# A change to a kernel

A Trainium2 kernel in Tile. Each change is traced through the code before it is run; then its result is given, and at the end why.

## The inputs

From the reference program:

~~~python
D_MODEL = 1024
BATCH = 1
SEQ = 256
DEPTH = 2
GRID_W = 64
CTX_LEN = 256
CHUNK = 128
EPS = 1e-6
ROPE_THETA = 10000.0
N_MOD = 9
A_WIDTH = D_MODEL // 2
A_GROUPS = 8
A_GROUP_DIM = A_WIDTH // A_GROUPS
ATT_HEADS = 8
ATT_KV_HEADS = 2
ATT_GROUP = ATT_HEADS // ATT_KV_HEADS
ATT_HEAD_DIM = (D_MODEL // 2) // ATT_HEADS
ATT_Q = ATT_HEADS * ATT_HEAD_DIM
ATT_KV = ATT_KV_HEADS * ATT_HEAD_DIM
EVEN_IN = 2 * A_WIDTH + ATT_Q + 2 * ATT_KV
EVEN_CAT = A_WIDTH + ATT_Q
ML_HEADS = 8
ML_QK_DIM = (D_MODEL // 2) // ML_HEADS
ML_V_DIM = D_MODEL // ML_HEADS
ML_QK = ML_HEADS * ML_QK_DIM
ML_V = ML_HEADS * ML_V_DIM
CONV_WIDTH = 3
ODD_IN = 2 * ML_QK + 2 * ML_V + 4 * ML_HEADS
FFN_HIDDEN = ((8 * D_MODEL // 3 + 127) // 128) * 128
N_EVEN = (DEPTH + 1) // 2
N_ODD = DEPTH // 2
kernel_name = "hybrid_gmlp_gqa_mlstm_dit_trunk"
_drawn_inputs = setup_inputs
def setup_inputs(seed: int = 0) -> dict:
    key = jax.random.key(seed)
    ks = jax.random.split(key, 24)
    def nrm(k, shape, scale=1.0):
        return jax.random.normal(k, shape, jnp.float32) * scale
    d, f = D_MODEL, FFN_HIDDEN
    gi = nrm(ks[18], (N_ODD, 2, ML_HEADS), 0.1)
    gf = jnp.linspace(3.0, 6.0, ML_HEADS, dtype=jnp.float32) + nrm(ks[19], (N_ODD, 2, ML_HEADS), 0.1)
    ml_gate_b = jnp.stack([gi[:, 0], gf[:, 0], gi[:, 1], gf[:, 1]], axis=1).reshape(N_ODD, 4 * ML_HEADS)
    return {
        "x": nrm(ks[0], (BATCH, SEQ, d)),
        "c": nrm(ks[1], (BATCH, d)),
        "ctx": nrm(ks[2], (BATCH, CTX_LEN, d)),
        "c_ctx": nrm(ks[3], (d,)),
        "mod_w": nrm(ks[4], (DEPTH, d, N_MOD * d), 0.5 * d ** -0.5),
        "mod_b": nrm(ks[5], (DEPTH, N_MOD * d), 0.1),
        "norm_g": 1.0 + nrm(ks[6], (DEPTH, 3, d), 0.1),
        "ffn_w13": nrm(ks[7], (DEPTH, 2, d, 2 * f), d ** -0.5),
        "ffn_w2": nrm(ks[8], (DEPTH, 2, f, d), f ** -0.5),
        "ab_w_in": nrm(ks[9], (N_EVEN, d, EVEN_IN), d ** -0.5),
        "ab_gate_norm_g": 1.0 + nrm(ks[10], (N_EVEN, A_WIDTH), 0.1),
        "ab_spatial_w": nrm(ks[11], (N_EVEN, A_GROUPS, CHUNK, CHUNK), CHUNK ** -0.5),
        "ab_spatial_b": 1.0 + nrm(ks[12], (N_EVEN, A_GROUPS, CHUNK), 0.1),
        "ab_q_norm_g": 1.0 + nrm(ks[13], (N_EVEN, ATT_HEAD_DIM), 0.1),
        "ab_k_norm_g": 1.0 + nrm(ks[14], (N_EVEN, ATT_HEAD_DIM), 0.1),
        "ab_w_out": nrm(ks[15], (N_EVEN, EVEN_CAT, d), EVEN_CAT ** -0.5),
        "ml_w_in": nrm(ks[16], (N_ODD, d, ODD_IN), d ** -0.5),
        "ml_conv_w": nrm(ks[17], (N_ODD, CONV_WIDTH, 2 * ML_QK), CONV_WIDTH ** -0.5),
        "ml_gate_b": ml_gate_b,
        "ml_out_norm_g": 1.0 + nrm(ks[20], (N_ODD, ML_V), 0.1),
        "ml_w_out": nrm(ks[21], (N_ODD, ML_V, d), ML_V ** -0.5),
        "final_norm_g": 1.0 + nrm(ks[22], (d,), 0.1),
    }
def setup_inputs(seed=0):
    import zlib
    import numpy as np
    out = dict(_drawn_inputs(seed))
    spreads = {}
    factors = {'ab_gate_norm_g': 3.298,
     'ab_spatial_b': 3.44,
     'ab_q_norm_g': 8.0,
     'ab_k_norm_g': 8.0,
     'ml_out_norm_g': 3.347}
    for name, (base, spread) in spreads.items():
        noise = np.random.default_rng([zlib.crc32(name.encode()), seed]).standard_normal(out[name].shape)
        drawn = base * np.exp(spread * noise) if base else spread * noise
        out[name] = jnp.asarray(drawn.astype(out[name].dtype))
    for name, factor in factors.items():
        out[name] = (out[name] * factor).astype(out[name].dtype)
    return out
~~~

## The kernel

This version passes the check below. Parts that the changes do not touch are left out, as marked.

~~~python
from contextlib import ExitStack
import concourse.bass as bass
import concourse.tile as tile
from concourse import mybir
from concourse.masks import make_identity
from concourse._compat import with_exitstack
F32 = mybir.dt.float32
F32R = mybir.dt.float32r
AF = mybir.ActivationFunctionType
ALU = mybir.AluOpType
AX = mybir.AxisListType
PSUM = bass.MemoryType.PSUM
P = 128
D = 1024
KD = D // P
T = 512
HT = 256
FH = 2816
KF = FH // P
EPS = 1e-6
HD = 64
LEAD = 60
FINK = 15
RAWPOKES = (8, 16)
OGS = {6: 2, 7: 2, 8: 2, 9: 0}
OGN = 1
POKES = (1, 3)
# ... lines 28 to 55 left out
):
# ... lines 57 to 61 left out
    const = ctx.enter_context(tc.tile_pool(name="const", bufs=1))
    zp = ctx.enter_context(tc.tile_pool(name="zp", bufs=1))
    rawp = ctx.enter_context(tc.tile_pool(name="rawp", bufs=4))
    whp = ctx.enter_context(tc.tile_pool(name="whp", bufs=4))
    tmp = ctx.enter_context(tc.tile_pool(name="tmp", bufs=2))
    mm = ctx.enter_context(tc.tile_pool(name="mm", bufs=4, space=PSUM))
    aux = ctx.enter_context(tc.tile_pool(name="aux", bufs=4, space=PSUM))
    def bank(name="ps"):
        return mm.tile([P, 512], F32, tag="mm", name=name)
    def abank(name="pa"):
        return aux.tile([P, 512], F32, tag="aux", name=name)
    def wraw(src, k0, nk, c0, ncol, p=None):
        raw = (p or rawp).tile([P, 2048], F32, tag="raw", name="raw", bufs=7 if p else 4)
        v = raw[:, : nk * ncol].rearrange("p (k c) -> p k c", c=ncol)
        nc.sync.dma_start(
            out=v,
            in_=src[k0 * P : (k0 + nk) * P, c0 : c0 + ncol].rearrange("(k p) c -> p k c", p=P),
        )
        return v
    def wsplit(view, a, b):
        hi_t = whp.tile([P, 1024], F32R, tag="whi", name="whi")
        lo_t = whp.tile([P, 1024], F32R, tag="wlo", name="wlo")
        hi = hi_t[:, : a * b].rearrange("p (a b) -> p a b", b=b)
        lo = lo_t[:, : a * b].rearrange("p (a b) -> p a b", b=b)
        act.copy(hi, view)
        dve.tensor_tensor(lo, view, hi.bitcast(F32), op=ALU.subtract)
        return hi, lo
    def mm3(ps, ah, al, bh, bl, start, stop):
        pe.matmul(ps, ah, bh, start=start, stop=False)
        pe.matmul(ps, ah, bl, start=False, stop=False)
        pe.matmul(ps, al, bh, start=False, stop=stop)
    def tr(out_ps, in_sb, n=P):
        pe.transpose(out_ps, in_sb, ident[:n, :n])
    def rstd_of(dst, src, scale):
        n = dst.shape[-1]
        dve.tensor_scalar(dst, src, scale, EPS, op0=ALU.mult, op1=ALU.add)
        pool.tensor_tensor(dst, dst, mhalf[: dst.shape[0], :n], op=ALU.pow)
    ident = const.tile([P, P], F32, name="ident")
    make_identity(nc, ident)
    ones = const.tile([P, P], F32, name="ones")
    dve.memset(ones, 1.0)
    mhalf = const.tile([P, 16], F32, name="mhalf")
    dve.memset(mhalf, -0.5)
    xstack = ctx.enter_context(ExitStack())
    xin = xstack.enter_context(tc.tile_pool(name="xin", bufs=4))
    xts = []
    for t in range(4):
        src = x[0] if t < 2 else cx[0]
        xt = xin.tile([P, D], F32, tag="xt", name="xt")
        nc.sync.dma_start(out=xt, in_=src[(t % 2) * P : (t % 2 + 1) * P, :])
        xts.append(xt)
    rows = tmp.tile([100, P], F32, tag="rows", name="rows", bufs=1)
# ... lines 114 to 118 left out
    nc.sync.dma_start(out=rows[96:100], in_=gate_g[0].rearrange("(r p) -> r p", p=P))
    cols_ps = abank("cols_ps")
    tr(cols_ps[:, :100], rows, 100)
    cols = const.tile([P, 100], F32, name="cols")
    dve.tensor_copy(cols, cols_ps[:, :100])
    s_st = const.tile([P, KD, 32], F32, name="s_st")
# ... lines 125 to 131 left out
    modb = const.tile([P, 2, 72], F32, name="modb")
    for l in range(2):
        br = xin.tile([72, P], F32, tag="brows", name="brows", bufs=2)
        nc.sync.dma_start(out=br, in_=mod_b[l].rearrange("(r p) -> r p", p=P))
        bp = abank("modb_ps")
        tr(bp[:, :72], br, 72)
        dve.tensor_copy(modb[:, l], bp[:, :72])
    modT = [const.tile([P, 72, 2], F32, name=f"modT{l}") for l in range(2)]
    def mod_load(l, r, p=None):
        return wraw(mod_w[l], 0, KD, r * 256, 256, p)
    def mod_round(l, r, raw):
        ps = abank("mod_ps")
        for i in range(4):
            for j in range(4):
# ... lines 146 to 154 left out
        sb = tmp.tile([P, P], F32, tag="mod_sb", name="mod_sb", bufs=1)
        act.copy(sb, ps[:, :P])
        pt = abank("modT_ps")
        tr(pt[:, :P], sb)
        part = tmp.tile([P, 2, 2], F32, tag="mod_part", name="mod_part")
        pv = pt[:, :P].rearrange("p (k b c) -> p k b c", k=2, b=2)[:, :, :, 0:2]
        bb = modb[:, l, 2 * r : 2 * r + 2].unsqueeze(2).to_broadcast([P, 2, 2])
        dve.tensor_tensor(part, pv[:, 0], bb, op=ALU.add)
        dve.tensor_tensor(modT[l][:, 2 * r : 2 * r + 2, :], pv[:, 1], part, op=ALU.add)
    filler = []
    current = [None]
    turn = [None]
    hidp = [None]
    def mod_round_dve(l, r, hp):
        acc = hp.tile([P, 2, 512], F32, tag="mod_acc", name="mod_acc", bufs=1)
        for kh in range(2):
            raw = wraw(mod_w[l], 4 * kh, 4, r * 512, 512)
            for k in range(4):
                for v in range(2):
                    s1 = s_st[:, 4 * kh + k, v : v + 1]
                    if kh == 0 and k == 0:
                        dve.tensor_scalar(acc[:, v], raw[:, k], s1, None, op0=ALU.mult)
                    else:
                        dve.scalar_tensor_tensor(acc[:, v], raw[:, k], s1, acc[:, v], op0=ALU.mult, op1=ALU.add)
                yield
        ps = abank("mod_ps")
        for j in range(4):
            v, hf = j // 2, j % 2
            pe.matmul(
                ps[32 * j : 32 * (j + 1), :256],
                ones[:, 0:32],
                acc[:, v, hf * 256 : (hf + 1) * 256],
                start=True,
                stop=True,
                tile_position=(0, 32 * j),
            )
        sb = tmp.tile([P, T], F32, tag="sil", name="mod_sb2", bufs=3)
        act.copy(sb[:, :256], ps[:, :256])
        pt = abank("modT_ps")
        for b in range(2):
            tr(pt[:, b * P : (b + 1) * P], sb[:, b * P : (b + 1) * P])
        dve.tensor_tensor(
            modT[l][:, 4 * r : 4 * r + 4, :].rearrange("p (h b) v -> p h b v", h=2),
            pt[:, :256].rearrange("p (b v h c) -> p h b v c", b=2, v=2, h=2)[:, :, :, :, 0],
            modb[:, l, 4 * r : 4 * r + 4].rearrange("p (h b) -> p h b", h=2).unsqueeze(3).to_broadcast([P, 2, 2, 2]),
            op=ALU.add,
        )
    def fill(n=1, more=True):
        for _ in range(n):
            while True:
                if current[0] is None:
                    if not filler:
                        return
                    turn[0] = filler.pop(0)
                    current[0] = mod_round_dve(*turn[0], hidp[0])
                with tc.high_priority(offset=LEAD):
                    done = next(current[0], "end") == "end"
                if done:
                    current[0] = None
                    if n == 1 and not more:
                        return
                    continue
                break
    def mvec(l, v):
        while current[0] is not None or filler:
            nxt_round = turn[0] if current[0] is not None else filler[0]
            if nxt_round > (l, v * 2 + 1):
                break
            fill(1)
        return modT[l][:, v * 8 : (v + 1) * 8, :]
    def new_z(n=T):
        return tuple(zp.tile([P, KD, T + 2], F32R, tag=tag, name=tag)[:, :, :n] for tag in ("zhi", "zlo"))
    def stats_from(acc, half):
        part, last = acc["sum"], acc["last"][half]
        st = abank("st_ps")
        for t in range(2):
            c0 = half * HT + t * P
            pe.matmul(st[:, t : t + 1], part[:, c0 : c0 + P], ones[:, 0:1], start=True, stop=False)
            pe.matmul(st[:, t : t + 1], last[:, t * P : (t + 1) * P], ones[:, 0:1], start=False, stop=True)
        return st[:, 0:2]
    pend = []
    def poke():
        if pend:
            pend.pop(0)()
    def settle():
        while pend:
            poke()
    def rstd(ssq):
        rs = tmp.tile([P, 2], F32, tag="rs", name="rs")
        rstd_of(rs, ssq, 1.0 / D)
        return rs
    def spread(rs):
        bc = abank("bc_ps")
        for t in range(2):
            dg = tmp.tile([P, P], F32, tag="diag", name="diag")
            dve.tensor_scalar(dg, ident, rs[:, t : t + 1], None, op0=ALU.mult)
            pe.matmul(bc[:, t * P : (t + 1) * P], ones, dg, start=True, stop=True)
        return bc
    def norm_z(l, i, half, bc, A, ks, z):
        B = mvec(l, 3 * i)
        sl = slice(half * HT, (half + 1) * HT)
        for k in ks:
            t = tmp.tile([P, HT], F32, tag="nt", name="nt", bufs=3)
# ... lines 258 to 261 left out
            dve.scalar_tensor_tensor(
# ... lines 263 to 265 left out
                z[0][:, k, sl].bitcast(F32),
                op0=ALU.add,
                op1=ALU.subtract,
            )
    def norm_A(A, l, i, ks):
        n = ks.stop - ks.start
        dve.scalar_tensor_tensor(
            A[:, ks],
            mvec(l, 3 * i + 1)[:, ks],
            1.0,
            ng[:, l, i, ks].unsqueeze(2).to_broadcast([P, n, 2]),
            op0=ALU.add,
            op1=ALU.mult,
        )
    def new_A(l, i):
        A = tmp.tile([P, KD, 2], F32, tag="normA", name="normA")
        norm_A(A, l, i, slice(0, KD))
        return A
    def resid(acc, d, ps, c0, n, gate):
        for half in range(2):
            a, b = max(c0, half * HT), min(c0 + n, (half + 1) * HT)
            if a >= b:
                continue
            dve.scalar_tensor_tensor(
                hT[:, d, a:b],
                ps[:, a - c0 : b - c0],
                gate[:, d, half : half + 1],
                hT[:, d, a:b],
                op0=ALU.mult,
                op1=ALU.add,
            )
        part = acc["sum"]
        if d == 0:
            act.activation(part[:, c0 : c0 + n], hT[:, d, c0 : c0 + n], AF.Square)
        elif d < KD - 1:
            sq = tmp.tile([P, T], F32, tag="sil", name="sq", bufs=3)
            act.activation(sq[:, :n], hT[:, d, c0 : c0 + n], AF.Square)
            dve.tensor_tensor(part[:, c0 : c0 + n], part[:, c0 : c0 + n], sq[:, :n], op=ALU.add)
        else:
            sq = tmp.tile([P, HT], F32, tag="sil", name="sqlast", bufs=3)
            act.activation(sq[:, :n], hT[:, d, c0 : c0 + n], AF.Square)
            acc["last"][c0 // HT] = sq
    def new_acc():
        return {"sum": tmp.tile([P, T], F32, tag="acc", name="acc", bufs=1), "last": {}}
    class Next:
        def __init__(self, l, i, halves=2):
            self.l, self.i, self.halves = l, i, halves
            self.z = None
        def prep(self):
            if self.z is None:
                self.z = new_z(T if self.halves == 2 else T + 2)
                self.A = new_A(self.l, self.i)
        def feature(self, d):
            if self.halves == 2:
                return
            if self.z is None:
                self.prep()
                B = mvec(self.l, 3 * self.i)[:, :, 0:1].to_broadcast([P, KD, 2])
# ... lines 324 to 327 left out
            t = tmp.tile([P, HT], F32, tag="nt", name="nt", bufs=3)
# ... lines 329 to 331 left out
        def half(self, acc, half):
# ... lines 333 to 336 left out
            def stats():
                got["rs"] = rstd(stats_from(acc, half))
            def scale():
                bc = spread(got["rs"])
                if self.halves == 1:
                    self.bc = hidp[0].tile([P, HT], F32, name="bcs")
                    act.copy(self.bc, bc[:, :HT])
                norm_z(self.l, self.i, half, bc, self.A, range(KD), self.z)
            pend.extend([stats, scale])
    class Final:
        def __init__(self):
            self.hg = None
            self.ps = {}
        def feature(self, d):
            if self.hg is None:
                self.hg = zp.tile([P, KD, T + 2], F32, tag="zhi", name="hg")
                self.ot = zp.tile([P, KD, T + 2], F32, tag="zlo", name="ot")
            dve.tensor_scalar(self.hg[:, d, :HT], hT[:, d, :HT], fing[:, d : d + 1], None, op0=ALU.mult)
        def turn(self, hf):
            for t in range(2):
                pt = abank("out_ps")
                for j in range(4):
                    tr(pt[:, j * P : (j + 1) * P], self.hg[:, hf * 4 + j, t * P : (t + 1) * P])
                self.ps[hf, t] = pt
        def finish(self, acc):
            rs = rstd(stats_from(acc, 0))
            self.turn(1)
            for hf in range(2):
                for t in range(2):
                    o = self.ot[:, hf * 2 + t, :512]
                    if t == 0:
                        act.activation(o, self.ps[hf, t], AF.Copy, scale=rs[:, t : t + 1])
                    else:
                        dve.tensor_scalar(o, self.ps[hf, t], rs[:, t : t + 1], None, op0=ALU.mult)
                    nc.sync.dma_start(out=out[0, t * P : (t + 1) * P, hf * 512 : (hf + 1) * 512], in_=o)
    def ffn(l, i, z, N, parts, nxt, fill13=0, fill2=0, first=None, raw=None, final=None):
        acc = new_acc()
        nf = [0.0]
        def tick(n):
            nf[0] += n
            while nf[0] >= 1.0:
                nf[0] -= 1.0
                fill(1)
        with tc.tile_pool(name=f"hid{l}{i}", bufs=1) as hp:
            hidp[0] = hp
            hh = hp.tile([P, KF, N], F32R, name="hh")
            hl = hp.tile([P, KF, N], F32R, name="hl")
            def hidden(f, pg, pu):
                sil = tmp.tile([P, T], F32, tag="sil", name="sil", bufs=3)
                act.activation(sil[:, :N], pg[:, :N], AF.Silu)
                dve.tensor_tensor(sil[:, :N], sil[:, :N], pu[:, :N], op=ALU.mult)
                act.copy(hh[:, f], sil[:, :N])
                dve.tensor_tensor(hl[:, f], sil[:, :N], hh[:, f].bitcast(F32), op=ALU.subtract)
            def hidden_raw(f, pg, pu):
                col = hp.tile([P, 2], F32, tag="col", name="col", bufs=2)
                gu = hp.tile([P, 2, HT], F32, tag="gu", name="gu", bufs=2)
                for n, ps in enumerate((pg, pu)):
                    dve.tensor_copy(col[:, n : n + 1], ps[:, HT : HT + 1])
                    dve.tensor_tensor(gu[:, n], ps[:, :HT], raw.bc, op=ALU.mult)
                sil = tmp.tile([P, T], F32, tag="sil", name="sil", bufs=3)
                act.activation(sil[:, :HT], gu[:, 0], AF.Silu, bias=col[:, 0:1])
                dve.scalar_tensor_tensor(sil[:, :HT], gu[:, 1], col[:, 1:2], sil[:, :HT], op0=ALU.add, op1=ALU.mult)
                act.copy(hh[:, f], sil[:, :HT])
                dve.tensor_tensor(hl[:, f], sil[:, :HT], hh[:, f].bitcast(F32), op=ALU.subtract)
            for cc in range(KF // 2):
                if cc == 0 and first is not None:
                    for j in range(2):
                        hidden(j, first[0][2 * j], first[0][2 * j + 1])
                    continue
                if cc == 1 and first is not None:
                    rg, ru = first[1]
                    hidden(2, first[0][4], first[0][5])
                else:
                    rg = wraw(w13[l, i], 0, KD, cc * 256, 256)
                    ru = wraw(w13[l, i], 0, KD, FH + cc * 256, 256)
                if cc == 0:
                    ws = [wsplit(r[:, :, j * P : (j + 1) * P], KD, P) for j in range(2) for r in (rg, ru)]
                    pss = [bank() for _ in range(4)]
                    if raw is not None:
                        order = [(a, k) for k in range(6) for a in (0, 1)]
                        order += [(a, k) for a in (0, 1) for k in (6, 7)]
# ... lines 418 to 428 left out
                    for n, (c0, c1) in enumerate(parts):
# ... lines 430 to 434 left out
                        for a, k in order:
                            if a == 0 and k in POKES:
                                poke()
                            mm3(
# ... lines 439 to 443 left out
                else:
                    for j in range(2):
                        if cc == 1 and j == 0 and first is not None:
                            continue
                        pss = []
                        for r in (rg, ru):
                            wh, wl = wsplit(r[:, :, j * P : (j + 1) * P], KD, P)
                            ps = abank("ps") if raw is not None and cc == 1 else bank()
                            for k in range(KD):
                                mm3(ps[:, :N], wh[:, k], wl[:, k], z[0][:, k, :N], z[1][:, k, :N], k == 0, k == KD - 1)
                            pss.append(ps)
                        hidden(cc * 2 + j, *pss)
                        tick(fill13)
            gate = tmp.tile([P, KD, 2], F32, tag="gate", name="gate")
            dve.tensor_scalar(gate, mvec(l, 2 + 6 * i), 0.5, None, op0=ALU.mult)
            for dp in range(KD // 2):
                last = dp == KD // 2 - 1
                for half, (c0, c1) in enumerate([(0, HT), (HT, T)] if last and N == T else [(0, N)]):
                    pss = [bank() for _ in range(2)]
                    for k0, nk in ((0, 8), (8, 7), (15, 7)):
                        if final is not None and last and k0 == FINK:
                            final.turn(0)
                        r = wraw(w2[l, i], k0, nk, dp * 256, 256)
                        for j in range(2):
                            wh, wl = wsplit(r[:, :, j * P : (j + 1) * P], nk, P)
                            for k in range(nk):
                                kk = k0 + k
                                if half == 1 and j == 0 and kk in (2, 6):
                                    poke()
                                mm3(
                                    pss[j][:, c0:c1], wh[:, k], wl[:, k],
                                    hh[:, kk, c0:c1], hl[:, kk, c0:c1], kk == 0, kk == KF - 1,
                                )
                        if not last:
                            tick(fill2)
                        elif half == 0 and k0 == 0:
                            while current[0] is not None:
                                fill(1, more=False)
                    for j in range(2):
                        resid(acc, dp * 2 + j, pss[j][:, c0:c1], c0, c1 - c0, gate)
                        if final is not None:
                            final.feature(dp * 2 + j)
                    if last and nxt is not None:
                        nxt.half(acc, half)
            if final is not None:
                final.finish(acc)
    def fm_weights(src, c0):
        r = wraw(src, 0, KD, c0, 256)
        return [wsplit(r[:, :, j * P : (j + 1) * P], KD, P) for j in range(2)]
    def fm_body(ws, z, N, consume, between=None):
        for j in range(2):
            wh, wl = ws[j]
            ps = bank()
            for k in range(KD):
                mm3(ps[:, :N], wh[:, k], wl[:, k], z[0][:, k, :N], z[1][:, k, :N], k == 0, k == KD - 1)
                if k == 3 and N == T:
                    yield
                if k == 3 and between is not None:
                    between()
            consume(j, ps[:, :N])
            yield
    def tm_weights(src, c0):
        r = wraw(src, 0, KD, c0, 256)
        return [wsplit(r[:, 4 * s : 4 * s + 4, :], 4, 256) for s in range(2)]
    def tm_tile(ws, t, z, consume, between=None):
        ps = bank()
        o = ps[:, :256]
        sl = slice(t * P, (t + 1) * P)
        for k in range(KD):
            wh, wl = ws[k // 4]
            if between is not None and k == 4:
                between()
            zh, zl = z[0][:, k, sl], z[1][:, k, sl]
# ... lines 517 to 520 left out
    def tm_body(ws, z, consume):
        for t in range(4):
            tm_tile(ws, t, z, consume)
            yield
    def stream(chunks):
        ws = chunks[0][0]()
        for n, (_, body) in enumerate(chunks):
            here = ws
            if n + 1 < len(chunks):
                ws = chunks[n + 1][0]()
            yield from body(here)
    def out_proj(load, korder, zh, zl, N, gate, nxt):
        acc = new_acc()
        for q in range(2):
# ... lines 535 to 538 left out
            for half, (c0, c1) in enumerate([(0, HT), (HT, T)] if N == T else [(0, N)]):
                pss = {}
                ko = (6 if N == T else 6) if q == 0 and half == 0 else 0
                def step(a, k):
                    if a not in pss:
                        pss[a] = (bank if a < 2 or N < T or ko == 0 else abank)()[:, : c1 - c0]
                    mm3(
                        pss[a], ws[a][0][:, k], ws[a][1][:, k],
                        zh[:, k, c0:c1], zl[:, k, c0:c1], k == korder[0], k == korder[-1],
                    )
# ... lines 549 to 555 left out
                for a in range(4):
                    for kn, k in enumerate(korder[ko:]):
                        if half == 1 and a == 0 and kn in (2, 6):
                            poke()
                        step(a, k)
                    resid(acc, q * 4 + a, pss[a], c0, c1 - c0, gate)
                    if q == 1:
                        for d in (a, 4 + a):
                            nxt.feature(d)
                if q == 1:
                    nxt.half(acc, half)
    def even_mixer(l, z, em, nxt):
        W = ab_w_in[0]
        rt = em.tile([P, 2, 2, HD], F32, name="rt")
        nc.sync.dma_start(out=rt, in_=rope_t.rearrange("(t p) a d -> p t a d", p=P))
        gb = em.tile([P, 2, HD], F32, name="gb")
        nc.sync.dma_start(out=gb[:, 0, :], in_=q_g[0].partition_broadcast(P))
        nc.sync.dma_start(out=gb[:, 1, :], in_=k_g[0].partition_broadcast(P))
        tabC = em.tile([P, 2, 2, HD], F32, name="tabC")
        tabS = em.tile([P, 2, 2, HD], F32, name="tabS")
# ... lines 576 to 583 left out
        kst = em.tile([P, 2, 2, T], F32R, name="kst")
        qst = {}
        lo64, hi64 = slice(0, 64), slice(64, 128)
        va = em.tile([P, 4, P], F32, name="va")
        cath = em.tile([P, KD, T], F32R, name="cath")
        catl = em.tile([P, KD, T], F32R, name="catl")
        qs = [em.tile([P, 512], F32, tag="qs", name=f"qs{t}", bufs=4) for t in range(4)]
        rsq = em.tile([P, 4, 8], F32, name="rsq")
        def ssq_rstd(ps, nh, dst, scale):
            n = nh * HD
            sq = em.tile([P, 256], F32, tag="qsq", name="qsq", bufs=2)
            act.activation(sq[:, :n], ps, AF.Square)
            dve.tensor_reduce(dst, sq[:, :n].rearrange("p (h d) -> p h d", d=HD), axis=AX.X, op=ALU.add)
            k = 1.0 / (scale * scale)
            dve.tensor_scalar(dst, dst, k / HD, k * EPS, op0=ALU.mult, op1=ALU.add)
            pool.tensor_tensor(dst, dst, mhalf[:, :nh], op=ALU.pow)
        def rope_g(t, ps, nh, which, dst):
# ... lines 601 to 605 left out
            s3 = tmp.tile([P, HT], F32, tag="nt", name="qs3", bufs=3)
# ... lines 607 to 618 left out
        def use_q(w):
            def f(t, ps):
                rope_g(t, ps, 4, 0, qs[t].rearrange("p (i w d) -> p i w d", w=2, d=HD)[:, :, w])
                ssq_rstd(ps, 4, rsq[:, t, 4 * w : 4 * w + 4], 0.125)
            return f
        def q_transpose(t):
            qst[t] = em.tile([P, 4, 2, P], F32R, tag="qst", name="qst", bufs=2)
            pt = abank("qT_ps")
            for p in range(4):
                tr(pt[:, p * P : (p + 1) * P], qs[t][:, p * P : (p + 1) * P])
            p3 = pt.rearrange("p (j t) -> p j t", j=4)
            for w in range(2):
                own, other = (lo64, hi64) if w == 0 else (hi64, lo64)
                act.copy(qst[t][own, :, w], p3[own])
                dve.tensor_tensor(qst[t][other, :, w], p3[own], qst[t][own, :, w].bitcast(F32), op=ALU.subtract)
        def k_transpose(t):
            pt = abank("kT_ps")
            for w in range(2):
                tr(pt[:, w * P : (w + 1) * P], kss[t][:, w * P : (w + 1) * P])
            sl = slice(t * P, (t + 1) * P)
            p3 = pt[:, : 2 * P].rearrange("p (w t) -> p w t", w=2)
            act.copy(kst[:, :, 0, sl], p3)
            dve.tensor_tensor(kst[:, :, 1, sl], p3, kst[:, :, 0, sl].bitcast(F32), op=ALU.subtract)
        def use_kv(t, ps):
            act.copy(va[:, t], ps[:, P : 2 * P])
            ks = em.tile([P, 2 * P], F32, tag="ks", name="ks", bufs=3)
            kt = tmp.tile([P, HT], F32, tag="nt", name="kt", bufs=3)[:, :P]
            rs = em.tile([P, 8], F32, tag="qrs", name="krs", bufs=3)
# ... lines 647 to 677 left out
        bbc = em.tile([P, 4, P], F32, name="bbc")
# ... lines 679 to 683 left out
        wsT = em.tile([P, 8, P], F32, name="wsT")
        for g2 in range(2):
            wr = tmp.tile([P, T], F32, tag="sil", name="wr", bufs=3).rearrange("p (g s) -> p g s", g=4)
# ... lines 687 to 691 left out
        vn = [em.tile([P, 512], F32, tag="qs", name=f"vn{t}", bufs=4) for t in range(4)]
        us = {}
        def gelu2(dst, ps, n):
            w = tmp.tile([P, T], F32, tag="sil", name="gl", bufs=3)[:, :n]
            act.activation(w, ps, AF.Square)
            pool.tensor_scalar(w, w, 0.044715, 1.0, op0=ALU.mult, op1=ALU.add)
            dve.tensor_tensor(w, w, ps, op=ALU.mult)
            act.activation(w, w, AF.Tanh, scale=0.7978845608028654)
            dve.scalar_tensor_tensor(dst, w, 1.0, ps, op0=ALU.add, op1=ALU.mult)
        def use_v(cv):
            def f(t, ps):
                vt = em.tile([P, 256], F32, tag="vt", name="vt", bufs=2)
                gelu2(vt, ps, 256)
                sq = em.tile([P, 256], F32, tag="qsq", name="vsq", bufs=2)
                act.activation(sq, vt, AF.Square)
                rs = em.tile([P, 8], F32, tag="qrs", name="vrs", bufs=3)
# ... lines 708 to 717 left out
        def gate_pair(i):
# ... lines 719 to 729 left out
            at = tmp.tile([P, T], F32, tag="sil", name="at", bufs=3)
# ... lines 731 to 741 left out
        def v_part(cv):
            return (lambda: tm_weights(W, 512 + cv * 256)) if cv else (lambda: wv0), lambda ws: tm_body(ws, z, use_v(cv))
        def u_part(cv):
            us[cv] = em.tile([P, 2, T], F32, tag="u", name="u", bufs=1)
            def use_u(j, ps):
                gelu2(us[cv][:, j], ps, T)
                gate_pair(2 * cv + j)
            return (lambda: fm_weights(W, cv * 256)), lambda ws: fm_body(ws, z, T, use_u)
        def gmlp():
            return stream([v_part(0), u_part(0), v_part(1), u_part(1)])
        units = [(t, p) for t in range(4) for p in range(4)]
        st = {}
        def keys(t):
            return (0, 4) if t < 2 else (2, 2)
        def att_score(n):
# ... lines 757 to 771 left out
            mx = em.tile([P, 2], F32, tag="mx", name="mx", bufs=3)
            sm = em.tile([P, 2], F32, tag="sm", name="sm", bufs=3)
            prs = []
            for w in range(2):
# ... lines 776 to 778 left out
                pr = em.tile([P, 512], F32, tag="pr", name="pr", bufs=4)
# ... lines 780 to 787 left out
        def att_transpose(n):
            t, p = units[n]
            nkt = keys(t)[1]
            nk = nkt * P
            for w in range(2):
                pt = bank("prT_ps")
                for kt in range(nkt):
                    tr(pt[:, kt * P : (kt + 1) * P], st[n][w][:, kt * P : (kt + 1) * P])
                pT = em.tile([P, 512], F32, tag="pT", name="pT", bufs=3)
                act.copy(pT[:, :nk], pt[:, :nk])
                st[n][w] = pT
# ... lines 799 to 826 left out
        def wout(dp):
            raw = rawp.tile([P, 2048], F32, tag="raw", name="raw")
            v = raw.rearrange("p (k c) -> p k c", c=256)
            cs = slice(dp * 256, (dp + 1) * 256)
            nc.sync.dma_start(out=v[:, 0:4], in_=ab_w_out[0, 0:512, cs].rearrange("(k p) c -> p k c", p=P))
            for w in range(2):
                nc.sync.dma_start(
                    out=v[64 * w : 64 * w + 64, 4:8],
                    in_=ab_w_out[0, 512 + 256 * w : 768 + 256 * w, cs].rearrange("(k p) c -> p k c", p=64),
                )
            return v
# ... lines 838 to 852 left out
    def odd_mixer(l, z, om, nxt):
        W = ml_w_in[0]
        VW = ML_V + 2
        def conv_silu(j, ps, N, dst):
            y = om.tile([P, T], F32, tag="gt", name="cy", bufs=7)
            act.activation(y[:, :N], ps, AF.Copy, scale=convw[:, 1, j : j + 1])
            y3 = y[:, :N].rearrange("p (s t) -> p s t", t=HT)
            p3 = ps.rearrange("p (s t) -> p s t", t=HT)
            dve.scalar_tensor_tensor(
                y3[:, :, 1:HT], p3[:, :, 0 : HT - 1], convw[:, 0, j : j + 1], y3[:, :, 1:HT], op0=ALU.mult, op1=ALU.add
            )
            dve.scalar_tensor_tensor(
                y3[:, :, 0 : HT - 1], p3[:, :, 1:HT], convw[:, 2, j : j + 1], y3[:, :, 0 : HT - 1], op0=ALU.mult, op1=ALU.add
            )
            act.activation(dst, y[:, :N], AF.Silu)
        qT = om.tile([P, 4, HT], F32, name="qT")
# ... lines 869 to 874 left out
        gw = rawp.tile([P, 2048], F32, tag="raw", name="gw")
        gwv = gw[:, :1024].rearrange("p (k c) -> p k c", c=P)
        pool.memset(gwv, 0.0)
        gbias = om.tile([P, 1], F32, name="gbias")
        pool.memset(gbias, 0.0)
        for gi, r0 in ((0, 0), (2, 32), (1, 64), (3, 96)):
# ... lines 881 to 891 left out
        G = om.tile([P, T], F32, tag="gt", name="G", bufs=7)
        act.activation(G, gps, AF.Identity, bias=gbias)
        selp = om.tile([P, 2, 8, 64], F32R, name="selp")
        selh = om.tile([P, 64], F32R, name="selh")
# ... lines 896 to 901 left out
        mask = om.tile([P, 2, P], F32, name="mask")
# ... lines 903 to 906 left out
        ab = om.tile([P, T], F32, tag="gt", name="ab", bufs=7)
        dve.scalar_tensor_tensor(ab[fr], G[fr], -1.0, G[fr], op0=ALU.mult, op1=ALU.max)
        act.activation(ab[fr], ab[fr], AF.Exp, scale=-1.0)
        uu = om.tile([P, T], F32, tag="gt", name="uu", bufs=7)
        dve.tensor_scalar(uu[fr], ab[fr], 1.0, None, op0=ALU.add)
        ln = om.tile([P, T], F32, tag="gt", name="ln", bufs=7)
# ... lines 913 to 916 left out
        LI = om.tile([64, T], F32, tag="gt", name="LI", bufs=7)
        LF = om.tile([64, T], F32, tag="gt", name="LF", bufs=7)
        def reorder(dst, src, rd, rs):
            for s in range(2):
                o = dst[rd : rd + 32, s * HT : (s + 1) * HT]
                a, b = (1 - s) * HT, (2 - s) * HT
                if rd % 64 == 0:
                    dve.tensor_copy(o, src[rs : rs + 32, a:b])
                else:
                    dve.tensor_copy(o, src[rs : rs + 32, a:b][:, ::-1])
# ... lines 927 to 930 left out
        bcum = om.tile([64, T], F32, tag="gt", name="bcum", bufs=7)
# ... lines 932 to 936 left out
        M = om.tile([64, T], F32, tag="gt", name="M", bufs=7)
        mst = om.tile([64, 4], F32, name="mst")
# ... lines 939 to 947 left out
        NM = om.tile([64, T], F32, tag="gt", name="NM", bufs=7)
        dve.tensor_scalar(NM, M, -1.0, None, op0=ALU.mult)
        aN = om.tile([64, 2], F32, name="aN")
        ep = om.tile([64, T], F32, tag="gt", name="ep", bufs=7)
        aj = om.tile([64, HT], F32, name="aj")
# ... lines 953 to 960 left out
        fl = om.tile([64, HT], F32, name="fl")
        dve.tensor_tensor(fl, NM[:, HT:T], bcum[:, HT:T], op=ALU.subtract)
        act.activation(fl, fl, AF.Exp)
        pk = om.tile([P, T], F32, tag="gt", name="pk", bufs=7)
# ... lines 965 to 968 left out
        pkl = om.tile([64, 3, HT], F32, name="pkl")
# ... lines 970 to 972 left out
        nms = om.tile([P, 2, HT], F32R, name="nms")
        act.copy(nms[0:64], pkl[:, 1:3])
        dve.tensor_tensor(nms[64:128], pkl[:, 1:3], nms[0:64].bitcast(F32), op=ALU.subtract)
        def sel(d, p):
            return selp[:, d, 2 * p : 2 * p + 2, :].rearrange("r h c -> r (h c)")
        tokc = om.tile([P, 4, P], F32, name="tokc")
        tokf = om.tile([P, 2, 64], F32, name="tokf")
        adec = om.tile([P, 8, 2], F32, name="adec")
        ogT = om.tile([P, 8], F32, name="ogT")
        og = tmp.tile([8, P], F32, tag="rows", name="og", bufs=1)
# ... lines 983 to 999 left out
        kT = om.tile([P, 4, T], F32, name="kT")
        def k_part(ck):
            return (lambda: fm_weights(W, 512 + ck * 256)), lambda ws: fm_body(
                ws, z, T, lambda j, ps: conv_silu(4 + ck * 2 + j, ps, T, kT[:, ck * 2 + j])
            )
        vs, sgs = {}, {}
        def v_part(p):
            def body(ws):
                vs[p] = om.tile([P, 4, 2, VW], F32, tag="v", name="v", bufs=2)
                pool.memset(vs[p][:, :, :, ML_V:VW], 1.0)
                return tm_body(
                    ws, z, lambda t, ps: act.copy(vs[p][:, t, :, 0:ML_V], ps.rearrange("p (h e) -> p h e", e=ML_V))
                )
            return (lambda: tm_weights(W, 1024 + p * 256)), body
        def o_part(p):
            def body(ws):
                sgs[p] = om.tile([P, 2, HT], F32, tag="sg", name="sg", bufs=4)
                def use_o(j, ps):
                    act.activation(sgs[p][:, j], ps, AF.Sigmoid)
                    dve.tensor_scalar(sgs[p][:, j], sgs[p][:, j], ogT[:, 2 * p + j : 2 * p + j + 1], None, op0=ALU.mult)
                return fm_body(ws, z, HT, use_o)
            return (lambda: fm_weights(W, 2048 + p * 256)), body
        def kvo():
            return stream([k_part(0), k_part(1), v_part(0)] + [o_part(p) for p in range(4)] + [v_part(p) for p in range(1, 4)])
        seq = ((2, 3, 0), (3, 2, 1))
        Cs, qas = {}, {}
        def states(p):
# ... lines 1027 to 1029 left out
            ek = om.tile([P, 6, P], F32, tag="ek", name="ek", bufs=2)
# ... lines 1031 to 1040 left out
            C = om.tile([P, 2, 2, VW], F32, tag="Cst", name="Cst", bufs=2)
# ... lines 1042 to 1064 left out
            qas[p] = om.tile([P, 2, HT], F32, tag="qa", name="qa", bufs=2)
# ... lines 1066 to 1073 left out
        rh = om.tile([P, 8, HT], F32R, name="rh")
        rl = om.tile([P, 8, HT], F32R, name="rl")
        wts, hss = {}, {}
        def weights(h):
# ... lines 1078 to 1092 left out
            wt = om.tile([P, 512], F32, tag="gt", name="wt", bufs=7)
# ... lines 1094 to 1105 left out
        def combine(h):
            p, w = h // 2, h % 2
            hp = slice(64 * w, 64 * w + 64)
            hs = om.tile([P, 2, ML_V], F32, tag="hs", name="hs", bufs=3)
            ss = om.tile([P, 2], F32, tag="ss", name="ss", bufs=3)
            for t in range(2):
# ... lines 1112 to 1121 left out
                dn = om.tile([P, 2], F32, tag="dn", name="dn", bufs=4)
# ... lines 1123 to 1128 left out
                sq = om.tile([P, ML_V], F32, tag="osq", name="osq", bufs=1)
# ... lines 1130 to 1134 left out
        def readout(h):
            pt = abank("hT_ps")
            for t in range(2):
                tr(pt[:, t * P : (t + 1) * P], hss[h][:, t])
            rr = om.tile([P, HT], F32, tag="gt", name="rr", bufs=7)
            dve.tensor_tensor(rr, pt[:, :HT], sgs[h // 2][:, h % 2], op=ALU.mult)
            act.copy(rh[:, h], rr)
            dve.tensor_tensor(rl[:, h], rr, rh[:, h].bitcast(F32), op=ALU.subtract)
        g = kvo()
        def run(n):
            for _ in range(n):
                next(g, None)
# ... lines 1147 to 1152 left out
        run(4)
        og_ = out_proj(lambda dp: wraw(ml_w_out[0], 0, KD, dp * 256, 256), list(range(KD)), rh, rl, HT, mvec(l, 5), nxt)
        for h in range(8):
            if h < 7 and h % 2 == 0:
                weights(h + 1)
            run(1)
            if h < 6:
                run(1)
            if h % 2 == 1 and h < 7:
                states(h // 2 + 1)
                weights(h + 1)
            combine(h)
            for _ in range(OGS.get(h, 0)):
                next(og_)
            if h > 0:
                readout(h - 1)
        for _ in range(OGS[8]):
            next(og_)
        readout(7)
        for _ in range(OGS[9]):
            next(og_)
        for _ in og_:
            pass
    hT = const.tile([P, KD, T], F32, name="hT")
    stat = const.tile([P, 4], F32, name="stat")
    pre = [(v * 4 + g) for g in range(4) for v in (1, 0)]
    raws = {}
    for t in range(4):
        xt = xts[t]
        sq = xin.tile([P, D], F32, tag="raw", name="sq", bufs=7)
# ... lines 1183 to 1193 left out
    A = tmp.tile([P, KD, 2], F32, tag="normA", name="normA")
    bcs = []
    for half in range(2):
        b = xin.tile([P, HT], F32, tag="bc", name="bc", bufs=2)
# ... lines 1198 to 1201 left out
    wraws = [rawp.tile([P, 2048], F32, tag="raw", name="raw0", bufs=4).rearrange("p (k c) -> p k c", c=256) for _ in wcol]
    first = [bank() for _ in range(4)] + [abank() for _ in range(2)]
    wsp = []
    for a in range(6):
        wp, nb = (whp, 4) if a < 4 else (xin, 2)
        wsp.append(
            [
                wp.tile([P, 1024], F32R, tag=tg, name=tg, bufs=nb).rearrange("p (k c) -> p k c", c=P)
# ... lines 1210 to 1212 left out
    def load_w(i, ks, cs):
        nc.sync.dma_start(
            out=wraws[i][:, ks, cs],
            in_=w13[0, 0][ks.start * P : ks.stop * P, wcol[i] + cs.start : wcol[i] + cs.stop].rearrange("(k p) c -> p k c", p=P),
        )
    def step(a, k):
        mm3(first[a], wsp[a][0][:, k], wsp[a][1][:, k], z[0][:, k], z[1][:, k], k == 0, k == KD - 1)
    def mod_part(g):
        mods = [(v * 4 + g, mod_load(0, v * 4 + g, xin)) for v in (1, 0)]
        ks = slice(2 * g, 2 * g + 2)
        for i in range(4):
            load_w(i, ks, slice(0, P if i >= 2 else 256))
        for r, raw in mods:
            mod_round(0, r, raw)
# ... lines 1227 to 1241 left out
    for i in (2, 3):
        load_w(i, slice(0, KD), slice(P, 256))
    first = (first, wraws[2:])
    xstack.close()
    HALVES = [(0, HT), (HT, T)]
    filler.extend([(0, r) for r in range(4, 18)] + [(1, r) for r in range(18)])
    nxt = Next(0, 1)
    ffn(0, 0, z, T, [(0, T)], nxt, fill13=3.5, fill2=4, first=first)
    z = nxt.z
    nxt = Next(0, 2)
    with tc.tile_pool(name="em", bufs=1) as em:
        even_mixer(0, z, em, nxt)
    z = nxt.z
    nxt = Next(1, 0)
    ffn(0, 1, z, T, HALVES, nxt, fill13=3, fill2=3.5)
    z = nxt.z
    nxt = Next(1, 1)
    ffn(1, 0, z, T, HALVES, nxt, fill13=3, fill2=3.5)
    z = nxt.z
    nxt = Next(1, 2, 1)
    with tc.tile_pool(name="om", bufs=1) as om:
        odd_mixer(1, z, om, nxt)
    ffn(1, 1, nxt.z, HT, [(0, HT)], None, raw=nxt, final=Final())
ML_V = 128
def _rope_tables():
    import numpy as np
    axis = HD // 2
    inv = (10000.0 ** (-np.arange(0, axis, 2, dtype=np.float32) / np.float32(axis))).astype(np.float32)
    tok = np.arange(HT)
    row, col = (tok // 64).astype(np.float32), (tok % 64).astype(np.float32)
    ar, ac = row[:, None] * inv, col[:, None] * inv
    tab = np.zeros((HT, 2, HD), np.float32)
    tab[:, 0] = np.concatenate([np.cos(ar), np.cos(ar), np.cos(ac), np.cos(ac)], axis=1)
    tab[:, 1] = np.concatenate([-np.sin(ar), np.sin(ar), -np.sin(ac), np.sin(ac)], axis=1)
    return tab
_INS = [
# ... lines 1278 to 1281 left out
_OUTS = [((1, 256, 1024), "float32")]
def kernel(**inputs):
# ... lines 1284 to 1292 left out
    for name, a in vals.items():
        arrays[f"in_{name}_dram"] = a
        args.append(nc.dram_tensor(f"in_{name}_dram", a.shape, _mybir.dt.from_np(a.dtype), kind="ExternalInput").ap())
    for i, (shape, dtype) in enumerate(_OUTS):
        dt = _mybir.dt.from_np(_np.dtype(dtype))
        args.append(nc.dram_tensor(f"out_{i}_dram", shape, dt, kind="ExternalOutput").ap())
# ... lines 1299 to 1303 left out
~~~

## The check

Each version is built for the chip and then run in the instruction-level simulator with its race detector on. The run must end, and the outputs must be finite and agree with the reference within bounds. A version can fail by a data race, a semaphore race, a deadlock, NaN or inf, wrong values, a read of memory that it has not written, or a refusal by the build. The simulator fills memory that was never written with NaN and refuses most reads of bytes that still belong to an earlier tile. Tile gives a tile its slot at its first write; tiles of one tag take their slots in the order in which the code first writes them, while other ready work may be reordered; a deadlock over slots is found when the kernel is built.

## Change 1, to the kernel above

~~~diff
--- before.py
+++ after.py
@@ -20,6 +20,14 @@
 EPS = 1e-6
 HD = 64
 LEAD = 60
+F13 = 4
+F2 = 4
+G13 = 3
+G2 = 3.5
+H13 = 3
+H2 = 3.5
+GROUPS = (((4, 6), (6, 10), (10, 18)), ((0, 4), (4, 6), (6, 18)))
+MAXG = 12
 FINK = 15
 RAWPOKES = (8, 16)
 OGS = {6: 2, 7: 2, 8: 2, 9: 0}
@@ -100,6 +108,9 @@
     make_identity(nc, ident)
     ones = const.tile([P, P], F32, name="ones")
     dve.memset(ones, 1.0)
+    onehot = const.tile([P, MAXG + 31], F32, name="onehot")
+    dve.memset(onehot, 0.0)
+    dve.memset(onehot[:, MAXG - 1 : MAXG], 1.0)
     mhalf = const.tile([P, 16], F32, name="mhalf")
     dve.memset(mhalf, -0.5)
     xstack = ctx.enter_context(ExitStack())
@@ -162,9 +173,11 @@
         dve.tensor_tensor(part, pv[:, 0], bb, op=ALU.add)
         dve.tensor_tensor(modT[l][:, 2 * r : 2 * r + 2, :], pv[:, 1], part, op=ALU.add)
     filler = []
+    group = {}
     current = [None]
     turn = [None]
     hidp = [None]
+    until = [(1, 17)]
     def mod_round_dve(l, r, hp):
         acc = hp.tile([P, 2, 512], F32, tag="mod_acc", name="mod_acc", bufs=1)
         for kh in range(2):
@@ -177,33 +190,41 @@
                     else:
                         dve.scalar_tensor_tensor(acc[:, v], raw[:, k], s1, acc[:, v], op0=ALU.mult, op1=ALU.add)
                 yield
-        ps = abank("mod_ps")
+        r0, n = next((a, b - a) for a, b in GROUPS[l] if a <= r < b)
+        m = r - r0
+        if m == 0:
+            group["ps"] = abank("mod_ps")
+        ps = group["ps"]
         for j in range(4):
             v, hf = j // 2, j % 2
             pe.matmul(
                 ps[32 * j : 32 * (j + 1), :256],
-                ones[:, 0:32],
+                onehot[:, MAXG - 1 - m : MAXG + 31 - m],
                 acc[:, v, hf * 256 : (hf + 1) * 256],
-                start=True,
-                stop=True,
+                start=(m == 0),
+                stop=(m == n - 1),
                 tile_position=(0, 32 * j),
             )
+        if m < n - 1:
+            return
         sb = tmp.tile([P, T], F32, tag="sil", name="mod_sb2", bufs=3)
         act.copy(sb[:, :256], ps[:, :256])
         pt = abank("modT_ps")
         for b in range(2):
             tr(pt[:, b * P : (b + 1) * P], sb[:, b * P : (b + 1) * P])
-        dve.tensor_tensor(
-            modT[l][:, 4 * r : 4 * r + 4, :].rearrange("p (h b) v -> p h b v", h=2),
-            pt[:, :256].rearrange("p (b v h c) -> p h b v c", b=2, v=2, h=2)[:, :, :, :, 0],
-            modb[:, l, 4 * r : 4 * r + 4].rearrange("p (h b) -> p h b", h=2).unsqueeze(3).to_broadcast([P, 2, 2, 2]),
-            op=ALU.add,
-        )
+        for v in range(2):
+            o = slice(4 * r0, 4 * (r0 + n))
+            dve.tensor_tensor(
+                modT[l][:, o, v].rearrange("p (i h b) -> p i h b", h=2, b=2),
+                pt[:, :256].rearrange("p (b v h i) -> p v i h b", b=2, v=2, h=2)[:, v, :n],
+                modb[:, l, o].rearrange("p (i h b) -> p i h b", h=2, b=2),
+                op=ALU.add,
+            )
     def fill(n=1, more=True):
         for _ in range(n):
             while True:
                 if current[0] is None:
-                    if not filler:
+                    if not filler or filler[0] > until[0]:
                         return
                     turn[0] = filler.pop(0)
                     current[0] = mod_round_dve(*turn[0], hidp[0])
@@ -216,9 +237,10 @@
                     continue
                 break
     def mvec(l, v):
+        end = next((b for a, b in GROUPS[l] if a <= 2 * v + 1 < b), 0) - 1
         while current[0] is not None or filler:
             nxt_round = turn[0] if current[0] is not None else filler[0]
-            if nxt_round > (l, v * 2 + 1):
+            if nxt_round > (l, end):
                 break
             fill(1)
         return modT[l][:, v * 8 : (v + 1) * 8, :]
@@ -477,7 +499,7 @@
                         if not last:
                             tick(fill2)
                         elif half == 0 and k0 == 0:
-                            while current[0] is not None:
+                            while current[0] is not None or (until[0] == (0, 17) and filler and filler[0] <= until[0]):
                                 fill(1, more=False)
                     for j in range(2):
                         resid(acc, dp * 2 + j, pss[j][:, c0:c1], c0, c1 - c0, gate)
@@ -1246,17 +1268,20 @@
     HALVES = [(0, HT), (HT, T)]
     filler.extend([(0, r) for r in range(4, 18)] + [(1, r) for r in range(18)])
     nxt = Next(0, 1)
-    ffn(0, 0, z, T, [(0, T)], nxt, fill13=3.5, fill2=4, first=first)
+    until[0] = (0, 17)
+    ffn(0, 0, z, T, [(0, T)], nxt, fill13=F13, fill2=F2, first=first)
     z = nxt.z
     nxt = Next(0, 2)
     with tc.tile_pool(name="em", bufs=1) as em:
         even_mixer(0, z, em, nxt)
     z = nxt.z
     nxt = Next(1, 0)
-    ffn(0, 1, z, T, HALVES, nxt, fill13=3, fill2=3.5)
+    until[0] = (1, 17)
+    ffn(0, 1, z, T, HALVES, nxt, fill13=G13, fill2=G2)
     z = nxt.z
     nxt = Next(1, 1)
-    ffn(1, 0, z, T, HALVES, nxt, fill13=3, fill2=3.5)
+    until[0] = (1, 17)
+    ffn(1, 0, z, T, HALVES, nxt, fill13=H13, fill2=H2)
     z = nxt.z
     nxt = Next(1, 2, 1)
     with tc.tile_pool(name="om", bufs=1) as om:
~~~

### Trace

1. Diff in order.
- Constants: fill rates, `GROUPS`, `MAXG = 12`.
- `onehot`: new const tile, [128, 43] F32, two DVE memsets.
- `group` dict and `until` cell: host state.
- `mod_round_dve`: one `aux` bank is held for a whole group. The stationary operand becomes a slice of `onehot`, with start only at m = 0 and stop only at m = n-1. Copy, transpose and add run once per group, with one add per v.
- `fill`: stops at `until[0]`.
- `mvec`: waits for the end of the group.
- ffn tail: a longer drain when `until[0] == (0, 17)`.
- Calls: `until` set three times; rates 4/4, 3/3.5, 3/3.5.

2. `onehot` bounds. The slice is `MAXG - 1 - m : MAXG + 31 - m`. At m = 0 it is 11:43, at m = 5 it is 6:38, at m = 11 it is 0:32. Width is always 32 and the tile has 43 columns. The one sits at column 11, so inside the slice it sits at index m. The largest group has 12 rounds, (6,18) in layer 1, so m reaches 11 and no further. Both memsets cover every byte read, and Tile orders memset, memset and matmul by the tile's history. The tile costs 172 bytes per partition before padding; the total cannot be formed from the printed lines.

3. Accumulation. Do four starts in one bank destroy each other? Matmul j writes partitions 32j to 32j+31, which is one quadrant. The Trainium skill's PSUM page says a first matmul clears the bits of the bank over only the quadrants it writes. At m = 0 each quadrant is therefore cleared and overwritten separately: row 0 gets the sums, rows 1 to 31 get 0. At m = 5 the matmul has no start, finds the bits set on columns 0 to 255, adds sums to row 5 and zeros elsewhere. At m = n-1 row n-1 arrives. Another start in this bank would break that, but `ps` is an own tile of one full bank and live tiles do not share a bank. The values closed here are finite.

4. Index map. Quadrant j = 2v + hf holds columns hf*256 to hf*256+255 of `acc[:, v]`. The transposes place block b's partition 32j + i at free position b*128 + v*64 + h*32 + i, which is `(b v h i)` with i of size 32. Selecting `[:, v, :n]` leaves (p, i, h, b). Destination `modT[l][:, o, v]` over `(i h b)` is block 4*(r0+i) + 2h + b. Column r*512 + h*256 + b*128 + c belongs to block 4r + 2h + b: equal. Shapes for n = 12: [128,12,2,2] on all three operands. One PSUM input and one SBUF input go to DVE, with an SBUF output, so this is legal. The map closes.

5. Fill counts. The `yield` sits in the k loop, so a round yields 8 times. ffn(0,0): cc = 0 gives no tick, cc = 1 gives one (j = 0 continues), cc = 2 to 10 give 18. So 19*4 = 76 fills. The w2 ticks for dp 0 to 2 are 9*4 = 36. Sum 112, and 14 rounds (4 to 17) need 14*8 = 112. The last generator is suspended at its eighth yield. In the tail `current[0]` is not None, `fill(1, more=False)` takes the end, sets None and returns; then filler[0] is (1,0) > (0,17), so the loop ends. Group (10,18) is emitted before `nxt.half`.

6. Does any `mvec` read too soon, or spin? Gate of ffn(0,0): `mvec(0, 2)`, 2v+1 = 5, group (4,6), end 5. After 76 fills the round is 13, so it breaks at once. `mvec(0, 3)` and `mvec(0, 4)` have end 9; `mvec(0, 5)` to `mvec(0, 8)` have end 17; all are emitted by then. `mvec(0, 0)` and `mvec(0, 1)` find no group, end is -1, and they return without a fill. A spin needs filler[0] both above `until` and at or below (l, end). With `until` at (0,17) that would require a layer 1 `mvec`. The first such uses belong to `Next(1, 0)`, which is worked in ffn(0,1) after `until[0] = (1, 17)`. The body of `half` is partly left out, but it runs no earlier than that call. No spin.

7. Layer 1. ffn(0,1): 20 ticks of 3 make 60, nine of 3.5 make 31, together 91. That is 11 rounds plus 3 yields. The tail finishes round 11. `until` is (1,17), so its second clause is false. Groups (0,4) and (4,6) are closed; (6,18) is open with m = 0 to 5 done. `Next(1, 0)` needs `mvec(1, 0)` and `mvec(1, 1)`, end 3, present. ffn(1,0): gate `mvec(1, 2)`, end 5, present. Its 60 w13 fills cover the remaining six rounds: 48 yields, and the next fill runs the end. `Next(1, 1)` needs end 17, present before its half. Every later `mvec` meets an empty filler.

8. Pools across the boundary. `mod_acc` comes from `hidp[0]`; round 11 ends inside ffn(0,1), so its acc is dead when that pool closes. Round 12 starts under the new pool. The open `ps` belongs to `aux`, which lives for the whole kernel. `group["ps"]` is replaced only at m = 0, after the prior group has been copied out.

9. Slots. Can the held bank starve `aux` with 4 slots? Allocation is from a free pool, so three remain. While a group is open the other users are `modT_ps` (the group's own end), `st_ps`, `bc_ps` and the two leftover `first` banks, which `hidden(2, ...)` consumes before any tick in ffn(0,0). Each is evacuated by work that does not need the group's end. `out_proj` takes two abanks, attention more, and the last ffn more, but no group is open in even_mixer (step 5), odd_mixer or ffn(1,1) (step 7). The single `mod_acc` buffer waits on the previous round's matmuls, which need no new slot for m > 0. No cycle.

10. Ordering of the held bank. ACT reads `ps` after the last matmul, and Tile tracks that tile, so PE and ACT do not meet in the bank. Rate 4 in ffn(0,0) loads a filler raw every fourth fill; its DVE consumers depend only on the DMA, `s_st` and acc, so `rawp` keeps turning.

11. Weighing. No fault was found. The riskiest access is the read of `ps` after up to twelve rounds in a held bank; `start=(m == 0)` together with the own bank closes it, `fill`'s `until` with the tail drain closes the layer 0 group before even_mixer, and the w13 fills of ffn(1,0) close the layer 1 group before odd_mixer. What remains is space or an unseen line. The forecast is a pass.

Verdict before the run: it passes the check (chance of passing: 88 in 100).

### Result

The version passed the check.

## Why change 1 passed

A near version read memory that it had not written, or went out of bounds:

~~~text
RuntimeError: Attempt to read data for sbuf tensor modT0_125 (id: 20) accessed memory that's uninitialized
~~~

From that version to this one:

~~~diff
--- before.py
+++ after.py
@@ -21,4 +21,10 @@
 HD = 64
 LEAD = 60
+F13 = 4
+F2 = 4
+G13 = 3
+G2 = 3.5
+H13 = 3
+H2 = 3.5
 GROUPS = (((4, 6), (6, 10), (10, 18)), ((0, 4), (4, 6), (6, 18)))
 MAXG = 12
@@ -172,4 +178,5 @@
     turn = [None]
     hidp = [None]
+    until = [(1, 17)]
     def mod_round_dve(l, r, hp):
         acc = hp.tile([P, 2, 512], F32, tag="mod_acc", name="mod_acc", bufs=1)
@@ -218,5 +225,5 @@
             while True:
                 if current[0] is None:
-                    if not filler:
+                    if not filler or filler[0] > until[0]:
                         return
                     turn[0] = filler.pop(0)
@@ -231,7 +238,8 @@
                 break
     def mvec(l, v):
+        end = next((b for a, b in GROUPS[l] if a <= 2 * v + 1 < b), 0) - 1
         while current[0] is not None or filler:
             nxt_round = turn[0] if current[0] is not None else filler[0]
-            if nxt_round > (l, v * 2 + 1):
+            if nxt_round > (l, end):
                 break
             fill(1)
@@ -492,5 +500,5 @@
                             tick(fill2)
                         elif half == 0 and k0 == 0:
-                            while current[0] is not None:
+                            while current[0] is not None or (until[0] == (0, 17) and filler and filler[0] <= until[0]):
                                 fill(1, more=False)
                     for j in range(2):
@@ -1261,5 +1269,6 @@
     filler.extend([(0, r) for r in range(4, 18)] + [(1, r) for r in range(18)])
     nxt = Next(0, 1)
-    ffn(0, 0, z, T, [(0, T)], nxt, fill13=3.5, fill2=4, first=first)
+    until[0] = (0, 17)
+    ffn(0, 0, z, T, [(0, T)], nxt, fill13=F13, fill2=F2, first=first)
     z = nxt.z
     nxt = Next(0, 2)
@@ -1268,8 +1277,10 @@
     z = nxt.z
     nxt = Next(1, 0)
-    ffn(0, 1, z, T, HALVES, nxt, fill13=3, fill2=3.5)
+    until[0] = (1, 17)
+    ffn(0, 1, z, T, HALVES, nxt, fill13=G13, fill2=G2)
     z = nxt.z
     nxt = Next(1, 1)
-    ffn(1, 0, z, T, HALVES, nxt, fill13=3, fill2=3.5)
+    until[0] = (1, 17)
+    ffn(1, 0, z, T, HALVES, nxt, fill13=H13, fill2=H2)
     z = nxt.z
     nxt = Next(1, 2, 1)
~~~

The easiest place to break is the deferred write of `modT`. A round no longer writes its blocks: `if m < n - 1: return` holds them until the group's last round. For group (10, 18) that is round 17.

The near version kept `nxt_round > (l, v * 2 + 1)`, sound only while every round wrote its own blocks. It issued 19·3.5 + 9·4 = 102.5, so 102 fills: 12 rounds of 8, then 6 yields of the 13th. Its tail finished that one, round 16, and left (0, 17). Rounds 10 to 16 had then written nothing to `modT[0]`. A later `mvec(0, 5)` compares (0, 17) with (0, 11) and breaks at once. Blocks 40 to 47 are read unwritten, matching "modT0_125 ... uninitialized". The exact reader is likely the even mixer's output gate, whose call is not printed.

Here `F13 = 4` gives 76 + 36 = 112 = 14·8 fills. The widened tail loop would drain any remainder while `hid00` is still open. `end` makes `mvec` ask for the group's last round, and `filler[0] > until[0]` keeps layer 1 rounds out of this span. The deciding rule comes from the code and the message: a reader must wait for the group's emission.

The trace in hindsight. The forecast was right. Steps 5 and 6 decided it: 112 fills meet 14 rounds of 8, and `mvec` waits for `end`. The pass settles, for the simulator, the index map of step 4, the accumulation of step 3 and the held `aux` bank of step 9. Step 2's space total could not be formed; the build accepted it. Step 7's 60 w13 fills assume that the partly left-out `cc == 0` branch has no `tick`; step 6 rests in part on the left-out body of `half`. The trace did not work out what the old `mvec` test would have done with groups, which is the near version's fault. Nothing was run on a chip.

To carry over. When per-round writes are deferred to the end of a group, check that every "is it ready" test compares with the group's last round, and count whether the issue schedule reaches that round before the first reader.
